# A change to a kernel

A Trainium2 kernel in raw Bass. Each change is traced through the code before it is run; then its result is given, and at the end why.

## The inputs

From the reference program:

~~~python
D_MODEL = 1024
BATCH = 1
SEQ = 512
DEPTH = 2
GRID_W = 64
CTX_LEN = 256
CONV_W = 1024
CONV_K = 3
N_HEADS = 8
N_KV_HEADS = 2
HEAD_DIM = 128
GROUP = N_HEADS // N_KV_HEADS
Q_BLOCK = 128
ROPE_THETA = 10000.0
ROPE_AXIS_DIM = HEAD_DIM // 2
ROPE_PAIRS = ROPE_AXIS_DIM // 2
ATTN_SCALE = HEAD_DIM ** -0.5
GLA_HEADS = 4
GLA_DK = D_MODEL // 2
GLA_DV = D_MODEL
GLA_DKH = GLA_DK // GLA_HEADS
GLA_DVH = GLA_DV // GLA_HEADS
GLA_RANK = 16
GLA_TAU = 16.0
GLA_CHUNK = 64
N_BRANCH = 3
EPS = 1e-6
IN_SPLITS = (CONV_W, CONV_W, CONV_W, CONV_W,
             N_HEADS * HEAD_DIM, N_KV_HEADS * HEAD_DIM, N_KV_HEADS * HEAD_DIM,
             N_HEADS * HEAD_DIM,
             GLA_DK, GLA_DK, GLA_DV, GLA_RANK, GLA_RANK, GLA_DV,
             N_BRANCH * D_MODEL)
IN_WIDTH = sum(IN_SPLITS)
DEPTH_2 = 1
HEAD_DIM_2 = 64
A_HEADS = 4
A_VDIM = 2 * HEAD_DIM_2
B_HEADS = 8
B_KV_HEADS = 2
B_WINDOW = 128
C_HEADS = 8
C_KV_HEADS = 2
CMP_BLOCK = 32
CMP_STRIDE = 16
CMP_HIDDEN = 256
def setup_inputs(seed=0):
    out = dict(first_inputs(seed))
    for name, value in second_inputs(seed + 1).items():
        if name != "x":
            out[name + "_2"] = value
    return out
def setup_inputs(seed=0):
    import zlib
    import numpy as np
    out = dict(_drawn_inputs(seed))
    spreads = {}
    factors = {'g_post': 3.087,
     'q_norm_g': 8.0,
     'k_norm_g': 8.0,
     'b_decay_fwd': 8.0,
     'b_decay_bwd': 8.0,
     'gla_norm_g': 7.551,
     'b_gate': 8.0,
     'sinks_2': 50.693,
     'qk_gain_2': 3.066,
     'diff_subln_2': 4.12}
    for name, (base, spread) in spreads.items():
        noise = np.random.default_rng([zlib.crc32(name.encode()), seed]).standard_normal(out[name].shape)
        drawn = base * np.exp(spread * noise) if base else spread * noise
        out[name] = __import__('jax').numpy.asarray(drawn.astype(out[name].dtype))
    for name, factor in factors.items():
        out[name] = (out[name] * factor).astype(out[name].dtype)
    return out
~~~

## The kernel

This version passes the check below. Parts that the changes do not touch are left out, as marked.

~~~python
from contextlib import ExitStack, contextmanager
import numpy as np
import concourse.bass as bass
from concourse import mybir
F32 = mybir.dt.float32
F32R = mybir.dt.float32r
ACT = mybir.ActivationFunctionType
ALU = mybir.AluOpType
AX = mybir.AxisListType
ds = bass.ds
P = 128
D = 1024
KT = D // P
LAT, CTX = 512, 256
ALL = LAT + CTX
LT, CT = LAT // P, CTX // P
NT = LT + CT
DEPTH = 2
HEADS, HD = 8, 128
GHEADS, DK, DV = 4, 128, 256
# ... lines 21 to 60 left out
def constants():
    i = np.arange(P)
    c = {"ident": np.eye(P), "ones": np.ones((P, P)), "blk": (i[:, None] // 64 == i[None] // 64),
# ... lines 64 to 96 left out
for _n, _w in (("ident", P), ("ones", P), ("blk", P), ("anti", P), ("rot", P), ("cos", LAT), ("sin", LAT),
# ... lines 98 to 102 left out
def constants2():
    dist = LAT - 1 - np.arange(TOE)
    n = np.maximum(dist, 0)
    nf = np.maximum(n, 1).astype(np.float32)
    large = 16 + (np.log(nf / np.float32(16)) / np.float32(np.log(128 / 16)) * 16).astype(np.int32)
# ... lines 108 to 121 left out
        self.eng, self.sem, self.base, self.k = eng, sem, 0, 0
# ... lines 123 to 134 left out
class Turns:
# ... lines 136 to 141 left out
    def number(self):
        return self.k + self.add * self.size
    def next(self):
        self.k += 1
    def uses_of(self, slot):
        return (self.k - slot + self.size - 1) // self.size + self.add
# ... lines 148 to 156 left out
def two_blocks(nc, a, out, stop=None):
    ctx = ExitStack()
    with ctx:
        def sb(name, shape):
            return ctx.enter_context(nc.sbuf_tensor(name, shape, F32))
        def sem(name):
            return ctx.enter_context(nc.semaphore(name))
        rounded_twin = {}
        def sb_twins(name, shape, cuts=()):
            with nc.sbuf_tensor(name, shape, F32) as plain:
                pass
            edges = [0, *cuts, int(np.prod(shape[1:]))]
            rounded_twin[plain[:].tensor.name] = [
                (lo, hi, ctx.enter_context(nc.sbuf_tensor(f"{name}_parts{lo}", [P, hi - lo], F32R)))
                for lo, hi in zip(edges, edges[1:])]
            return plain
        def as_part(x):
            at = x.offset
            for lo, hi, twin in rounded_twin[x.tensor.name]:
                if lo <= at < hi:
                    return bass.AP(twin[:].tensor, at - lo, [[hi - lo, P]] + [list(d) for d in x.ap][1:])
# ... lines 178 to 191 left out
        ps = ctx.enter_context(nc.psum_tensor("ps", [P, 8 * 512], F32))
# ... lines 193 to 215 left out
        ident, ones, blk, anti, rot = (const(n) for n in ("ident", "ones", "blk", "anti", "rot"))
# ... lines 217 to 259 left out
        gkE = take(2, 8 * P)
# ... lines 261 to 322 left out
        def parts(hi, lo):
            return as_part(hi), as_part(lo)
# ... lines 325 to 340 left out
        def bank(b, n=512):
# ... lines 342 to 345 left out
        kturn, s_new = ps[:, 4 * 512 + P:4 * 512 + 2 * P], ps[:, 7 * 512 + DV:8 * 512]
        w_landed = [sem(f"w_landed{s}") for s in range(RING)]
        w_used = sem("w_used")
# ... lines 349 to 354 left out
        pair_free = [sem(f"pair_free{s}") for s in range(2)]
# ... lines 356 to 359 left out
        sq_ready, sq_used, ms_done, rs_ready = sem("sq_ready"), sem("sq_used"), sem("ms_done"), sem("rs_ready")
        cond_tanh, cond_ready, z_tanh, mod_read = sem("cond_tanh"), sem("cond_ready"), sem("z_tanh"), sem("mod_read")
        scores_done, max_done, exp_done, prob_done = (sem(n) for n in ("scores_done", "max_done", "exp_done", "prob_done"))
        turned, pT_ready, pv_done, head_out = (sem(n) for n in ("turned", "pT_ready", "pv_done", "head_out"))
        qsq_ready, qms_done, qms_read, qrs_ready = (sem(n) for n in ("qsq_ready", "qms_done", "qms_read", "qrs_ready"))
        qn_ready, rot_done, rot_read, q_ready = (sem(n) for n in ("qn_ready", "rot_done", "rot_read", "q_ready"))
        za_tanh, za_silu = sem("za_tanh"), sem("za_silu")
        wd_zero, wd_in = sem("wd_zero"), sem("wd_in")
        dec_done, dec_ln, la_ready = sem("dec_done"), sem("dec_ln"), sem("la_ready")
        sum_done, e_ready, qk_ready, att_done = (sem(n) for n in ("sum_done", "e_ready", "qk_ready", "att_done"))
# ... lines 370 to 376 stand in the diff
        relb_ready = sem("relb_ready")
        in2, tab2_turned, rows_done, rows_kept = sem("in2"), sem("tab2_turned"), sem("rows_done"), sem("rows_kept")
        rows_mm, lam_sum, w1_in, hid_ready, hid_done = (sem(n) for n in ("rows_mm", "lam_sum", "w1_in", "hid_ready", "hid_done"))
        tk_twice = sem("tk_twice")
        hx_ready, gelu_arg, gelu_tanh = sem("hx_ready"), sem("gelu_arg"), sem("gelu_tanh")
        bias_even, bias_odd = sem("bias_even"), sem("bias_odd")
        sq2_ready, ms2_done, rs2_ready = sem("sq2_ready"), sem("ms2_done"), sem("rs2_ready")
        n2_ready, scores2, max2, exp2 = sem("n2_ready"), sem("scores2"), sem("max2"), sem("exp2")
        prob2_ready, turned2, pT2_ready, pv2 = sem("prob2_ready"), sem("turned2"), sem("pT2_ready"), sem("pv2")
        sqA_ready, msA_done, rsA_ready, nA_ready = sem("sqA_ready"), sem("msA_done"), sem("rsA_ready"), sem("nA_ready")
# ... lines 387 to 392 left out
        for i in range(4):
            pT_use = 7 * i
            for kind, g, subs in (("A", 0, ("c",)), ("B", 0, ("b",)), ("B", 1, ("b",)),
                                  ("C", 0, ("sel", "win", "cmp")), ("C", 1, ("sel", "win", "cmp"))):
                for sub in subs:
                    for qt in range(LT):
                        lo = max(qt - 1, 0) * P if kind == "B" else 0
                        w = NB2 if sub == "cmp" else (qt + 1) * P - lo
                        for part in ("c0", "c1") if sub == "c" else (sub,):
                            heads2.append(dict(i=i, kind=kind, g=g, qt=qt, sub=part, lo=lo, w=w, turn=turns2,
# ... lines 403 to 424 left out
        def row(buf, j, lo=0, hi=None):
            if isinstance(j, int):
                return buf[:, j, lo:hi]
            return buf[:, ds(j, 1), lo:hi].rearrange("p a n -> p (a n)")
# ... lines 429 to 461 left out
        def fill_edges(l, i):
            steps, places = KT * GLA_FILL[l][i], GLA_PLACES[l][i]
            edges = [-(-steps * p // places) for p in range(places + 1)]
            return edges + [steps] * (2 * NT + 1 - places)
# ... lines 466 to 468 left out
        GU = [gla_units(l) for l in range(DEPTH)]
        NU = 2 * NT
        F_BASE = [0, GHEADS * GU[0][1]]
        QU = [NT, LT]
        U_BASE = [0, HEADS * NT]
# ... lines 474 to 477 left out
        def _(sp):
            tiles = Turns(RING)
            def load(src, kt=KT, m=P):
                if not (isinstance(tiles.number(), int) and tiles.number() < RING):
                    sp.wait_ge(w_used, tiles.number() + 1 - RING)
# ... lines 483 to 518 left out
            def bring_x(before, n, kept, used=None):
                if before:
                    sp.wait_ge(phase, 3 * phases_to(before))
                else:
                    sp.wait_ge(w_used, used)
                for h in range(2):
                    sp.wait_ge(x_kept[h], 16 * kept)
# ... lines 526 to 533 left out
            for l in range(DEPTH):
# ... lines 535 to 605 left out
                for s in range(8):
                    if s == 4:
                        bring_x("branch0_0" if l == 0 else None, ALL, l + 1, tiles.number() - 4)
# ... lines 609 to 621 left out
            def load_halves(c, i):
                sp.wait_ge(w_used, tiles.number() + 1 - RING)
# ... lines 624 to 642 left out
            for b in range(3):
                wbr = a["w_branch_2"][0, b]
                with sp.Fori(0, KT // 2) as i, tiles.loop(i, KT // 2, 4):
                    for s in range(2):
# ... lines 647 to 650 left out
                        else:
                            sp.wait_ge(w_used, tiles.number() + 1 - RING)
# ... lines 653 to 657 left out
            for s in range(8):
                if s == 4:
                    bring_x(None, LAT, 3, tiles.number() - 4)
# ... lines 661 to 673 left out
        def _(pool):
            tiles, splits = Turns(RING), Turns(RING)
            v = nc.gpsimd
            def split(kt=KT, m=P):
                s, h = tiles.slot(), splits.slot()
                pool.wait_ge(w_landed[s], tiles.earlier() * 32 + 32)
                pool.wait_ge(w_used, tiles.number() + 1 - RING)
                raw = ring[:, s, 0:kt, 0:m]
                hi = rounded_tile(h)[:, 0:kt, 0:m]
                v.tensor_tensor(hi, raw, ones[:, 0:m].unsqueeze(1).to_broadcast([P, kt, m]), ALU.mult).then_inc(w_rounded, 1)
                pool.wait_ge(w_rounded, splits.number() + 1)
                v.tensor_tensor(ringR[:, s, 0:kt, 0:m], raw, hi.bitcast(F32), ALU.subtract).then_inc(w_split, 1)
# ... lines 686 to 716 left out
        def _(pe):
# ... lines 718 to 725 left out
            def all_read():
                for s in range(2):
                    pe.wait_ge(pair_free[s], uses.uses_of(s))
            def begin_tile():
                pe.wait_ge(w_split, splits.number() + 1)
                pe.wait_ge(pair_free[uses.slot()], uses.earlier())
# ... lines 732 to 734 left out
            def end_tile(last):
                last.then_inc(w_used, 1)
# ... lines 737 to 743 left out
            def tile_step(w, s, src, k, lo, hi, kt=KT, m=P):
                return product_of_parts(pair(s)[0:m, lo:hi], [t[:, k, 0:m] for t in w], [x[:, k, lo:hi] for x in src],
                                        k == 0, k == kt - 1)
            def turned_tile(src, n=ALL, kt=KT, m=P, rows=None, between={}):
                w, s = begin_tile()
                for lo, hi in spans(n):
                    for k in range(kt):
                        if rows is not None and lo == 0:
                            pe.wait_ge(rows[0], rows[1] + k + 1)
                        last = tile_step(w, s, src, k, lo, hi, kt, m)
                        if lo == 0:
# ... lines 755 to 757 left out
            def token_tile(nt=NT, m=P):
                w, s = begin_tile()
                for t in range(nt):
# ... lines 761 to 765 left out
            def two_token_tiles(nt, between={}):
                assert splits.slot() == tiles.slot()
                pe.wait_ge(w_split, splits.number() + 2)
                pe.wait_ge(pair_free[uses.slot()], uses.earlier())
                first = uses.slot()
                uses.next()
                s = tiles.slot()
                two = slice(0, 4, 3) if s == 3 else slice(s, s + 2)
                w = whi[:, two], ringR[:, two]
                for t in range(nt):
                    if t == LT:
                        pe.wait_ge(pair_free[uses.slot()], uses.earlier())
                        uses.next()
                    at = (first + t // LT) % 2 * 1024 + t % LT * 256
                    o = ps[:, at:at + 256].rearrange("p (a m) -> p a m", a=2)
# ... lines 781 to 786 stand in the diff
                for _ in range(2):
                    tiles.next()
                    splits.next()
            parts_made, made_h = [0], [0]
            def square_sum(f, n):
                pe.wait_ge(sq_ready, norms[0] * KT + f + 1)
                for lo, hi in spans(n):
                    last = mm(bank(4, 1024)[:, lo:hi], ones, sqb[:, f % 2, lo:hi], f == 0, f == KT - 1)
                last.then_inc(sq_used, 1)
                if f == KT - 1:
# ... lines 797 to 808 left out
            for j in range(3):
                n = N_ROWS[j]
                nc.tensor.transpose(bank(4 + j, n), tab[j][0:n, :], ident[0:n, 0:n]).then_inc(par_turned, 1)
            for f in range(KT):
                pe.wait_ge(pair_free[uses.slot()], uses.earlier())
                for t in range(NT):
                    last = nc.tensor.transpose(pair(uses.slot())[:, t * P:(t + 1) * P],
                                               y_in[:, t, f * P:(f + 1) * P], ident)
# ... lines 817 to 827 left out
            for l in range(DEPTH):
                n = ALL if l == 0 else LAT
                qu = QU[l]
                if l == 0:
                    mean_square(ALL)
                    pe.wait_ge(cond_ready, DEPTH)
                    with pe.Fori(0, 2) as i, tiles.loop(i, 2, 4), uses.loop(i, 2, 4):
                        for _ in range(4):
                            pe.wait_ge(w_landed[tiles.slot()], tiles.earlier() * 32 + 32)
                            pe.wait_ge(pair_free[uses.slot()], uses.earlier())
# ... lines 838 to 840 left out
                            last.then_inc(w_used, 1)
# ... lines 842 to 864 left out
                def norm_mm(c, m, free=None):
                    pe.wait_ge(qsq_ready, c + 1)
                    pe.wait_ge(*(free or (rot_read, c)))
                    for lo, hi in spans(m):
                        last = mm(bank(4, 1024)[:, lo:hi], ones, qsq[:, lo:hi], True, True)
# ... lines 870 to 881 left out
                def step(h):
                    kv, last_head = h // 4, h + 1 == HEADS
                    q, nq = qT[:, h % 2], qT[:, (h + 1) % 2]
                    u0 = U_BASE[l] + h * qu
                    hn = HEADS * l + h
                    c = nb + 3 + h
                    def scores(t):
                        if t == 0:
                            pe.wait_ge(q_ready, c)
                        pe.wait_ge(prob_done, u0 + t)
# ... lines 892 to 897 left out
                    def turn(t, free):
                        pe.wait_ge(prob_done, u0 + t + 1)
                        pe.wait_ge(*free)
                        for s in range(NT if t < LT else CT):
                            x = nc.tensor.transpose(bank(4, 1024)[:, s * P:(s + 1) * P],
                                                    prob[:, t % 2, s * P:(s + 1) * P], ident)
                        x.then_inc(turned, 1)
                    steps = KT * len(spans(n))
                    def fill(parts_):
                        for _, k0, k1 in parts_:
                            if k0 == 0:
                                begin_tile()
                            w, s = this_tile(), uses.slot()
                            for k in range(k0, k1):
                                last = tile_step(w, s, hP, k % KT, *spans(n)[k // KT])
                            if k1 == steps:
                                end_tile(last)
                    table = FILL_LAST[l] if last_head else FILL[l]
                    for t in range(qu):
                        before, after = table[t]
                        scores(t)
                        fill(before)
                        free = (pT_ready, u0 + t) if t else (head_out, hn)
# ... lines 921 to 926 left out
                        fill(after)
                        turn(t, free)
                    fill(table[qu][0])
                    pe.wait_ge(pT_ready, u0 + qu)
# ... lines 931 to 937 left out
                for h in range(HEADS):
                    step(h)
# ... lines 940 to 944 left out
                if phase_end(f"branch1_{l}"):
                    return
                turned_tile(hP, ALL, m=32)
                all_read()
                units, nf = GU[l]
                turned_tile(hP, n)
                def head(i):
                    last_head = i + 1 == GHEADS
                    hh = i + GHEADS * l
                    u0 = hh * NU
                    f0 = i * nf + F_BASE[l]
                    fillers, edges = gla_fillers(l, i), fill_edges(l, i)
                    room = 1 if n == ALL else 2
                    def fill(p):
                        for step in range(edges[p], edges[p + 1]):
                            at, k = divmod(step, KT)
                            if k == 0:
                                pe.wait_ge(w_split, splits.number() + 1)
                                pe.wait_ge(gate_tanh, gates_out[0] + sum(b is not None for b in fills[:len(fills) + 1 - room]))
                                pe.wait_ge(zz_done, z_out[0] + sum(b is None for b in fills[:len(fills) + 1 - room]))
                                fills.append(fillers[at][0])
                            o = pair(0, 1024) if room == 1 else bank(1 - len(fills) % 2)
                            for lo, hi in spans(n):
                                last = product_of_parts(o[:, lo:hi], [t[:, k] for t in this_tile()],
                                                        [x[:, k, lo:hi] for x in hP], k == 0, k == KT - 1)
                            if k == KT - 1:
                                last.then_inc(w_used, 1)
                                tiles.next()
                                splits.next()
                    def decays():
                        pe.wait_ge(wd_in, 64 * (l + 1))
                        pe.wait_ge(grs_ready, hh * 2)
                        pe.wait_ge(s_ready, u0)
                        for d in range(2):
                            for t in range(NT):
                                last = mm(bank(4 + 2 * d, 1024)[:, t * P:(t + 1) * P], gr[0:33, t * P:(t + 1) * P],
                                          gwd[0:33, d, i * P:(i + 1) * P], True, True)
                        last.then_inc(dec_done, 1)
                    two_token_tiles(NT, {1: [decays]})
                    turned_tile(hP)
# ... lines 985 to 991 stand in the diff
                        for c, at, w in pieces:
                            for h in range(2):
                                last = mm(bank(c, w), gla_parts[h][:, d, t], sums_part[:, d, at:at + w], h == 0, h == 1)
                        last.then_inc(sum_done, 1)
# ... lines 996 to 1001 stand in the diff
                            for lv in range(LEVELS):
                                mm(bank(5, 1024)[:, lv * P:(lv + 1) * P], gkE[:, j % 2, lv * P:(lv + 1) * P],
                                   gqE[:, j % 3, (lv + 1) * P:(lv + 2) * P], True, True)
                            mm(bank(5, 1024)[:, 7 * P:8 * P], gk[:, t * P:(t + 1) * P], gq[:, t * P:(t + 1) * P],
                               True, True).then_inc(att_done, 1)
                    def outputs(j):
                        d, t, full, _, f = units[j]
                        if full:
                            pe.wait_ge(s_ready, u0 + j)
                            pe.wait_ge(att_ready, f0 + f + 1)
                            pe.wait_ge(o_read, f0 + f)
                            for v in range(2):
                                mm(bank(7, DV)[:, v * P:(v + 1) * P], gS[:, d, v * P:(v + 1) * P], gqE[:, j % 3, 0:P],
                                   True, False)
                                last = mm(bank(7, DV)[:, v * P:(v + 1) * P], gv[:, t, v * P:(v + 1) * P], gatt[:, f % 2],
                                          False, True)
                            last.then_inc(o_done, 1)
# ... lines 1019 to 1041 stand in the diff
                            last = mm(bank(4, 1024)[:, lo:hi], ones, gsq[:, v, lo:hi], v == 0, v == 1)
                    last.then_inc(gms_done, 1)
                for i in range(GHEADS):
                    head(i)
                gates_out[0] += 2 * KT
                z_out[0] += KT
                if phase_end(f"gla{l}"):
                    return
                branch(n)
                if phase_end(f"branch2_{l}"):
# ... lines 1052 to 1069 left out
            for w_ in range(2):
                for lo, hi in ((0, 512), (512, TOE)):
                    last = mm(pair(w_)[0:20, lo:hi], relb[0:BUCKETS + 1, 0:20], onehot[0:BUCKETS + 1, w_, lo:hi], True, True)
# ... lines 1073 to 1086 left out
            for kv in range(2):
                nc.tensor.transpose(bank(6 + kv, 16), posrow[0:16, kv], ident[0:16, 0:16]).then_inc(tab2_turned, 1)
            if phase_end("kv2"):
                return
            for kv in range(2):
                for g in range(2):
                    for r in range(2):
                        last = mm(bank(2 * kv + g)[r * 64:(r + 1) * 64], ident[:, g * 64:(g + 1) * 64], tk[:, kv], True, True)
# ... lines 1095 to 1122 left out
            def scores(n):
# ... lines 1124 to 1135 left out
                k = kc[g:g + 64, u["g"] * NB2:(u["g"] + 1) * NB2] if u["sub"] == "cmp" else k[:, u["lo"]:u["lo"] + u["w"]]
                mm(b, q, k, True, True).then_inc(scores2, 1)
            def turn(n):
# ... lines 1139 to 1145 left out
                if u["sub"] == "cmp":
                    last = nc.tensor.transpose(bank(4 + tn % 2)[0:NB2, 0:P], src[:, 0:NB2], ident)
                else:
                    for k in range(u["w"] // P):
                        last = nc.tensor.transpose(bank(4 + tn % 2)[:, k * P:(k + 1) * P], src[:, k * P:(k + 1) * P], ident)
                last.then_inc(turned2, 1)
            def values(i, kind, g, step, per):
# ... lines 1153 to 1155 left out
                if step == 0:
# ... lines 1157 to 1174 left out
                for args in sum(steps[step * per:(step + 1) * per], []):
                    last = mm(*args)
                if (step + 1) * per >= len(steps):
                    last.then_inc(pv2, 1)
            def fill(i):
                at, k = divmod(fill_steps[0], KT)
                if k == 0:
                    pe.wait_ge(w_split, splits.number() + 1)
                    pe.wait_ge(rs2_ready, fill_event(at % 4, i))
                w = this_tile()
                last = product_of_parts(bank(2), [t[:, k] for t in w], [x[:, k, 0:LAT] for x in hP], k == 0, k == KT - 1)
                if k == KT - 1:
                    last.then_inc(w_used, 1)
                    tiles.next()
                    splits.next()
                fill_steps[0] += 1
# ... lines 1191 to 1194 left out
            for n in range(4 * NS2 + 3):
# ... lines 1196 to 1205 left out
                if i < 3:
                    for _ in range(FILL_AT.count(m % 10)):
                        fill(i)
# ... lines 1209 to 1232 left out
            with pe.Fori(0, 4) as i, tiles.loop(i, 4, 8), uses.loop(i, 4, 2), splits.loop(i, 4, 8):
                for _ in range(2):
                    pe.wait_ge(pair_free[uses.slot()], uses.earlier())
                    for f in range(4):
                        pe.wait_ge(w_split, splits.number() + 1)
# ... lines 1238 to 1241 left out
                        last.then_inc(w_used, 1)
# ... lines 1243 to 1247 left out
            for t in range(LT):
                if t >= 2:
                    pe.wait_ge(out_copied, t - 1)
                for f in range(KT):
                    last = nc.tensor.transpose(pair(uses.slot(), 1024)[:, f * P:(f + 1) * P], xT[:, f, t * P:(t + 1) * P], ident)
# ... lines 1253 to 1256 left out
        def _(act):
# ... lines 1258 to 1267 left out
            def product():
                act.wait_ge(w_used, tiles.number() + 1)
                return uses.slot()
            def release(ins):
                ins.then_inc(pair_free[uses.slot()], 1)
# ... lines 1273 to 1277 left out
            def last_read():
                k = uses.k - 1
                act.wait_ge(pair_free[k % 2], k // 2 + 1 + uses.add)
            def log_and_exp_table():
                nc.scalar.preload_act_table_set("natural_log_exp_and_others")
            def inverse_root(dst, lnbuf, src, count, sem_read=None):
                ins = do(lnbuf, src, ACT.Ln, scale=1.0 / count, bias=eps)
                if sem_read is None:
                    own(ins)
                    own.settle()
                else:
# ... lines 1289 to 1295 stand in the diff
                    act.wait_ge(sq_used, c - 1)
                do(sqb[:, f % 2, 0:dst_n], src, ACT.Square).then_inc(sq_ready, 1)
            def root_of_squares(n):
                norms[0] += 1
                log_and_exp_table()
                act.wait_ge(sq_used, norms[0] * KT)
                inverse_root(rs[:, 0:n], lnb[:, 0:n], bank(4, n), D).then_inc(rs_ready, 1)
            def squares(src, n, new=False):
                for f in range(KT):
                    if new:
                        rows_in[0] += 1
                        act.wait_ge(x_new, rows_in[0])
# ... lines 1308 to 1313 left out
            def round_input(dst, n, keeps=True):
                kept[0] += keeps
                for f in range(KT):
                    normed[0] += 1
                    act.wait_ge(h_ready, normed[0])
                    if keeps:
                        act.wait_ge(x_kept[f // 4], 16 * kept[0])
                    do(dst[:, f, 0:n], hT[:, f, 0:n], ACT.Copy).then_inc(h_hi, 1)
            def scale_input(l):
                kept[0] += 1
                for f in range(KT):
                    act.wait_ge(h_scaled, KT * l + f + 1)
                    for k, (lo, hi) in enumerate(spans(ALL)):
                        own(do(hT[:, f, lo:hi], hT[:, f, lo:hi], ACT.Identity, scale=scale1[:, f, k:k + 1],
                               bias=mods[:, 24 * l + f, k:k + 1]))
                    act.wait_ge(x_kept[f // 4], 16 * kept[0])
# ... lines 1330 to 1334 left out
            for f in range(KT):
                act.wait_ge(x_turned, f + 1)
                do(xT[:, f, :], pair(uses.slot()), ACT.Copy).then_inc(pair_free[uses.slot()], 1)
# ... lines 1338 to 1351 left out
            for l in range(DEPTH):
                n = ALL if l == 0 else LAT
                qu = QU[l]
                if l == 0:
                    for k in range(DEPTH):
                        act.wait_ge(cond_ready, k)
                        do(cond_t, par[k][:, R_C:R_C + 16], ACT.Tanh, scale=0.5).then_inc(cond_tanh, 1)
                    squares(xT, ALL)
                    skip(8)
                    act.wait_ge(mods_ready, 1)
                else:
# ... lines 1363 to 1370 stand in the diff
                    p = product()
                    act.wait_ge(qms_done, c)
                    do(qsq[:, 0:m], pair(p, m), ACT.Square).then_inc(qsq_ready, 1)
                    skip()
                def root_tile(c, m):
                    if c - nb >= 3:
                        log_and_exp_table()
                    act.wait_ge(qms_done, c + 1)
                    act.wait_ge(qn_ready, c)
                    inverse_root(qrs[:, 0:m], qln[:, 0:m], bank(4, m), HD, (qms_read, c + 1)).then_inc(qrs_ready, 1)
# ... lines 1381 to 1387 left out
                def step(h):
                    last_head = h + 1 == HEADS
                    u0 = U_BASE[l] + h * qu
                    hn = HEADS * l + h
                    c = nb + 3 + h
                    def exp(t):
                        w = ALL if t < LT else CTX
                        act.wait_ge(max_done, u0 + t + 1)
                        do(bank(6, w), bank(6, w), ACT.Exp, scale=HD ** -0.5, bias=stat[:, t % 2, 1:2],
                           accum_out=stat[:, t % 2, 2:3]).then_inc(exp_done, 1)
                    def copy(t):
                        act.wait_ge(turned, u0 + t + 1)
# ... lines 1400 to 1407 left out
                    for t in range(qu):
# ... lines 1409 to 1414 left out
                        if t == (GATE_AT_LAST if last_head else GATE_AT)[l]:
                            p = product()
                            keep_gate(1, h, pair(p, n), n)
                            act.sem_inc(pair_free[p], 1)
                            skip()
                    p = product()
# ... lines 1421 to 1423 left out
                for h in range(HEADS):
                    step(h)
# ... lines 1426 to 1430 left out
                p = product()
                do(gr[0:32, :], pair(p)[0:32, :], ACT.Copy).then_inc(pair_free[uses.slot()], 1)
# ... lines 1433 to 1437 left out
                units, nf = GU[l]
                def queries():
                    p = product()
                    release(do(gq[:, 0:n], pair(p, n), ACT.Copy, scale=DK ** -0.5))
                def head(i):
                    last_head = i + 1 == GHEADS
                    hh = i + GHEADS * l
                    u0 = hh * NU
                    fillers, edges = gla_fillers(l, i), fill_edges(l, i)
                    room = 1 if n == ALL else 2
                    filled = [0]
                    def fill_out(p):
                        while (filled[0] + 1) * KT <= edges[p + 1] and filled[0] < len(fillers):
                            b, f = fillers[filled[0]]
                            product()
# ... lines 1453 to 1469 left out
                        own.settle()
                        own(do(gtmp[:, d], gtmp[:, d], ACT.Exp, scale=-1.0))
                        own.settle()
                        do(gtmp[:, d], gtmp[:, d], ACT.Ln, bias=one).then_inc(dec_ln, 1)
                    copy_values(gv)
                    p = product()
                    release(do(gk, pair(p), ACT.Copy))
                    def exponentials(j):
                        act.wait_ge(sum_done, u0 + j + 1)
                        e = gE if units[j][2] else gE[:, 0:9:8]
# ... lines 1480 to 1490 stand in the diff
                    yh = y[:, 2 * i:2 * i + 2, 0:n]
                    do(gsq[:, :, 0:n], yh, ACT.Square).then_inc(gsq_ready, 1)
                    if not last_head:
                        queries()
                    log_and_exp_table()
                    act.wait_ge(gms_done, hh + 1)
                    inverse_root(gtmp[:, 0, 0:n], gtmp[:, 1, 0:n], bank(4, n), DV, (grs_ready, hh * 2 + 1))\
                        .then_inc(grs_ready, 1)
                queries()
                for i in range(GHEADS):
# ... lines 1501 to 1506 left out
                def gates_of_conv():
                    p = product()
# ... lines 1509 to 1511 left out
                    p = product()
                    do(bcopy[:, 0:n], pair(p, n), ACT.Copy).then_inc(pair_free[p], 1)
# ... lines 1514 to 1536 left out
                for f in range(KT):
                    p = product()
# ... lines 1539 to 1567 left out
            def tokens_out(dst):
                p = product()
# ... lines 1570 to 1573 left out
            def normed2(c):
                p = product()
# ... lines 1576 to 1578 left out
            def two_out(*dst):
                product()
# ... lines 1581 to 1584 left out
            for kv in range(2):
                p = product()
# ... lines 1587 to 1593 left out
            p = product()
# ... lines 1595 to 1623 left out
            def copy(n):
# ... lines 1625 to 1633 left out
                else:
                    k0 = pT_slot(u["use"]) + u["lo"] // P
# ... lines 1636 to 1640 left out
            for n in range(4 * NS2):
# ... lines 1642 to 1646 left out
                if i < 3 and m % 10 == 7:
                    product()
# ... lines 1649 to 1665 left out
            def gate2():
                p = product()
# ... lines 1668 to 1688 left out
            for f in range(FF // P):
                p = product()
# ... lines 1691 to 1707 left out
        def _(dve):
# ... lines 1709 to 1719 left out
            def product():
                dve.wait_ge(w_used, tiles.number() + 1)
                return uses.slot()
            def release(ins):
                ins.then_inc(pair_free[uses.slot()], 1)
# ... lines 1725 to 1729 left out
            def all_read():
                for s in range(2):
                    dve.wait_ge(pair_free[s], uses.uses_of(s))
            def last_read():
                k = uses.k - 1
                dve.wait_ge(pair_free[k % 2], k // 2 + 1 + uses.add)
# ... lines 1736 to 1758 left out
            def branch(b, l, n, by_rows=False):
# ... lines 1760 to 1762 left out
                for f in range(KT):
                    p = product()
# ... lines 1765 to 1793 left out
            for l in range(DEPTH):
# ... lines 1795 to 1799 left out
                if l == 0:
# ... lines 1801 to 1807 left out
                    for b in range(2):
                        for q in range(4):
                            weigh_mods(b, b, (2 * q, 2 * q + 1))
                            p = product()
# ... lines 1812 to 1842 left out
                def norm_tile(c, dst, g, m):
                    s = uses.slot()
                    dve.wait_ge(qrs_ready, c + 1)
                    stt(dst[:, 0:m], pair(s, m), g, qrs[:, 0:m], ALU.mult, ALU.mult).then_inc(pair_free[s], 1)
# ... lines 1847 to 1867 left out
                def step(h):
                    last_head = h + 1 == HEADS
                    u0 = U_BASE[l] + h * qu
# ... lines 1871 to 1873 left out
                    def maximum(t):
                        w = ALL if t < LT else CTX
                        st = stat[:, t % 2]
                        dve.wait_ge(scores_done, u0 + t + 1)
# ... lines 1878 to 1880 left out
                    def normalise(t):
                        w = ALL if t < LT else CTX
                        st = stat[:, t % 2]
                        dve.wait_ge(exp_done, u0 + t + 1)
                        own(v.reciprocal(st[:, 3:4], st[:, 2:3]))
                        own.settle()
                        if t >= 2:
                            dve.wait_ge(turned, u0 + t - 1)
# ... lines 1889 to 1901 left out
                    p = product()
                    dve.wait_ge(za_tanh, hn + 1)
                    dve.wait_ge(head_out, hn)
                    stt(zsi[:, 0:n], zth[:, 0:n], 1.0, pair(p, n), ALU.add, ALU.mult).then_inc(pair_free[p], 1)
# ... lines 1906 to 1910 left out
                for h in range(HEADS):
                    step(h)
# ... lines 1913 to 1924 left out
                units, nf = GU[l]
                skip()
                def head(i):
                    hh = i + GHEADS * l
                    u0 = hh * NU
                    f0 = i * nf + F_BASE[l]
                    fillers, edges = gla_fillers(l, i), fill_edges(l, i)
                    room = 1 if n == ALL else 2
                    filled = [0]
                    def fill_out(p):
                        while (filled[0] + 1) * KT <= edges[p + 1] and filled[0] < len(fillers):
# ... lines 1936 to 1949 left out
                        v.tensor_tensor(gla_parts[1][:, d].rearrange("p t m -> p (t m)"), gtmp[:, d],
                                        gla_parts[0][:, d].rearrange("p t m -> p (t m)").bitcast(F32),
                                        ALU.subtract).then_inc(la_ready, 1)
                    own(v.memset(gS, 0.0))
                    for s in range(2):
                        k = uses.k - 1 - s
                        dve.wait_ge(pair_free[k % 2], k // 2 + 1 + uses.add)
                    def decayed(j):
                        d, t, full = units[j][:3]
                        q_, k_ = (x[:, t * P:(t + 1) * P].unsqueeze(1).to_broadcast([P, 8, P]) for x in (gq, gk))
# ... lines 1960 to 1965 stand in the diff
                            own(v.tensor_tensor(gqE[:, j % 3].rearrange("p (l t) -> p l t", l=8), gE[:, 0:8], q_, ALU.mult))
                            ins = v.tensor_tensor(gkE[:, j % 2].rearrange("p (l t) -> p l t", l=8), gE[:, 1:9], k_, ALU.mult)
                        else:
                            ins = v.tensor_tensor(gkE[:, j % 2, 7 * P:8 * P], gE[:, 8], gk[:, t * P:(t + 1) * P], ALU.mult)
                        ins.then_inc(qk_ready, 1)
                    def mask(j):
                        d, t, full, seen, f = units[j]
                        if not full:
                            return
                        dve.wait_ge(att_done, f0 + f + 1)
                        dve.wait_ge(att_ready, f0 + f)
                        v.tensor_tensor(gam, bank(5, 1024).rearrange("p (l t) -> p l t", l=8), pairs[:, d],
                                        ALU.mult).then_inc(masked, 1)
                        dve.wait_ge(masked, f0 + f + 1)
                        dve.wait_ge(o_done, f0 + max(f - 1, 0))
                        v.tensor_reduce(gatt[:, f % 2], gam.rearrange("p l t -> p t l"), AX.X, ALU.add).then_inc(att_ready, 1)
                    def keep(j):
                        d, t, full, seen, f = units[j]
                        dve.wait_ge(s_done, u0 + j + 1)
                        if full:
                            dve.wait_ge(o_done, f0 + f + 1)
                            ts_ = slice(t * P, (t + 1) * P)
                            dst = y[:, 2 * i:2 * i + 2, ts_]
                            o_ = bank(7, DV).rearrange("p (a t) -> p a t", a=2)
                            if seen:
                                dve.wait_ge(o_read, f0 + f)
                                v.tensor_tensor(dst, dst, o_, ALU.add).then_inc(o_read, 1)
                            else:
                                v.tensor_copy(dst, o_).then_inc(o_read, 1)
                        own.settle()
                        dve.wait_ge(s_ready, u0 + j)
# ... lines 1997 to 2005 stand in the diff
                    keep(NU - 1)
                    dve.wait_ge(grs_ready, hh * 2 + 2)
                    for a_ in range(2):
                        dst = row(y, 2 * i + a_, 0, n)
                        ins = stt(dst, dst, par[l][:, R_GLAG + a_:R_GLAG + a_ + 1], gtmp[:, 0, 0:n], ALU.mult, ALU.mult)
                        if a_ == 0:
                            own(ins)
                        else:
                            ins.then_inc(gla_out, 1)
                    own.settle()
# ... lines 2016 to 2032 left out
                edges = (0, LAT + 1, LAT + 2, LAT + 2 + CTX + 1)
                for e in edges:
# ... lines 2035 to 2037 left out
                def conv_row(i):
                    if l == 0:
                        weigh_mods(i + 2, 0, range(4))
                    p = product()
                    dve.wait_ge(z_tanh, i + KT * l + 1)
                    last_read()
                    stt(tmp[:, 0:n], tha[:, 0:n], 1.0, pair(p, n), ALU.add, ALU.mult).then_inc(pair_free[p], 1)
# ... lines 2045 to 2050 left out
                    p = product()
                    last_read()
                    for at, o, w in stretches:
# ... lines 2054 to 2057 left out
                        else:
                            ins.then_inc(pair_free[p], 1)
                    dve.wait_ge(pair_free[p], uses.earlier() + 1)
# ... lines 2061 to 2069 left out
                    p = product()
                    own.settle()
                    v.tensor_tensor(row(y, i, 0, n), tmp[:, 0:n], pair(p, n), ALU.mult).then_inc(pair_free[p], 1)
# ... lines 2073 to 2102 left out
                for f in range(KT):
                    own(v.tensor_tensor(y[:, f, 0:n], y[:, f, 0:n], rs[:, 0:n], ALU.mult))
                    own.settle()
                    for k, (lo, hi) in enumerate(spans(n)):
                        ins = stt(xT[:, f, lo:hi], y[:, f, lo:hi], gpost[:, f, k:k + 1], xT[:, f, lo:hi], ALU.mult, ALU.add)
                        if hi < n:
# ... lines 2109 to 2262 left out
            for b in range(2):
                with dve.Fori(0, KT // 2) as i, tiles.loop(i, KT // 2, 4), uses.loop(i, KT // 2, 4), \
                        own.loop(i, KT // 2, 2):
                    for s in range(2):
                        skip()
                        p = product()
# ... lines 2269 to 2283 left out
            for f in range(KT):
                skip()
                p = product()
# ... lines 2287 to 2302 left out
            with dve.Fori(0, 2) as i, tiles.loop(i, 2, 4), uses.loop(i, 2, 4):
                for s in range(4):
                    product()
# ... lines 2306 to 2308 left out
            for f in range(FF // P):
                u = bank(2 * product())
# ... lines 2311 to 2313 left out
                hi, rest = uP[0][f].bitcast(F32), uP[1][f]
                if len(rest.shape) == 3:
                    hi, u = (x.rearrange("p (a n) -> p a n", a=2) for x in (hi, u))
                release(v.tensor_tensor(rest, u, hi, ALU.subtract))
            if phase_end("up"):
                return
            with dve.Fori(0, 4) as i, tiles.loop(i, 4, 8), uses.loop(i, 4, 2):
                for s in range(2):
                    for _ in range(3):
                        tiles.next()
                    dve.wait_ge(w_used, tiles.number() + 1)
# ... lines 2325 to 2347 left out
~~~

## The check

Each version is built for the chip and then run in the instruction-level simulator with its race detector on. The run must end, and the outputs must be finite and agree with the reference within bounds. A version can fail by a data race, a semaphore race, a deadlock, NaN or inf, wrong values, a read of memory that it has not written, or a refusal by the build. The simulator fills memory that was never written with NaN and refuses most reads of bytes that still belong to an earlier tile.

## Change 1, to the kernel above

~~~diff
--- before.py
+++ after.py
@@ -370,7 +370,7 @@
         att_ready, k_turned, kN_ready = sem("att_ready"), sem("k_turned"), sem("kN_ready")
         o_done, o_read, s_done, s_ready = sem("o_done"), sem("o_read"), sem("s_done"), sem("s_ready")
         gsq_ready, gms_done, grs_ready, gla_out = (sem(n) for n in ("gsq_ready", "gms_done", "grs_ready", "gla_out"))
-        masked = sem("masked")
+        masked, values_half = sem("masked"), sem("values_half")
         gate_tanh, gate_kept = sem("gate_tanh"), sem("gate_kept")
         zf_tanh, zz_done = sem("zf_tanh"), sem("zz_done")
         gin_landed, acc_made = [sem(f"gin_landed{s}") for s in range(4)], sem("acc_made")
@@ -781,6 +781,8 @@
                     for k in range(KT):
                         last = product_of_parts(o, [x[:, k, t * P:(t + 1) * P] for x in hP], [z[:, :, k, :] for z in w],
                                                 k == 0, k == KT - 1)
+                    if nt > LT and t == LT - 1:
+                        last.then_inc(values_half, 1)
                     for extra in between.get(t, ()):
                         extra()
                 last.then_inc(w_used, 2)
@@ -985,7 +987,6 @@
                     def exponents(j):
                         d, t, full = units[j][:3]
                         pe.wait_ge(qk_ready, u0 + j)
-                        pe.wait_ge(kN_ready, u0 + j)
                         pe.wait_ge(la_ready, hh * 2 + d + 1)
                         pieces = [(2 + c, c * 512, w) for c, w in ((0, 512), (1, 512), (2, P))] if full else \
                             [(2, 0, P), (4, 8 * P, P)]
@@ -996,6 +997,7 @@
                     def levels(j):
                         d, t, full, _, f = units[j]
                         pe.wait_ge(qk_ready, u0 + j + 1)
+                        pe.wait_ge(kN_ready, u0 + j)
                         nc.tensor.transpose(kturn, gkE[:, j % 2, 7 * P:8 * P], ident).then_inc(k_turned, 1)
                         if full:
                             pe.wait_ge(masked, f0 + f)
@@ -1019,23 +1021,24 @@
                         pe.wait_ge(kN_ready, u0 + j + 1)
                         pe.wait_ge(s_ready, u0 + j)
                         mm(s_new, gkN[:, j % 2], gv[:, t], True, True).then_inc(s_done, 1)
+                    pe.wait_ge(pair_free[1], uses.uses_of(1))
+                    exponents(0)
                     all_read()
-                    exponents(0)
                     fill(0)
                     for j in range(NU):
-                        levels(j)
                         if j + 1 < NU:
                             exponents(j + 1)
+                        levels(j)
                         fill(j + 1)
                         if j:
                             outputs(j - 1)
-                    outputs(NU - 1)
                     if not last_head:
                         pe.wait_ge(qk_ready, u0 + NU)
-                        pe.wait_ge(masked, f0 + nf)
                         pe.wait_ge(gate_tanh, gates_out[0] + sum(b is not None for b in fills))
                         pe.wait_ge(zz_done, z_out[0] + sum(b is None for b in fills))
                         turned_tile(hP, n)
+                    outputs(NU - 1)
+                    pe.wait_ge(masked, f0 + nf)
                     pe.wait_ge(gsq_ready, hh + 1)
                     for lo, hi in spans(n):
                         for v in range(2):
@@ -1289,7 +1292,7 @@
                     ins.then_inc(sem_read[0], 1)
                     act.wait_ge(*sem_read)
                 return do(dst, lnbuf, ACT.Exp, scale=-0.5)
-            rows_in, kept = [0], [0]
+            rows_in, kept, halves = [0], [0], [0]
             def square_row(f, src, dst_n):
                 c = norms[0] * KT + f
                 if f >= 2:
@@ -1363,8 +1366,12 @@
                     squares(xT, ALL, new=True)
                 scale_input(l)
                 def copy_values(dst):
-                    product()
+                    halves[0] += 1
                     for lo, hi in ((0, LT), (LT, NT)):
+                        if lo:
+                            act.wait_ge(w_used, tiles.number() + 1)
+                        else:
+                            act.wait_ge(values_half, halves[0])
                         src = pair(uses.slot(), (hi - lo) * 256)
                         release(do(dst[:, lo:hi], src.rearrange("p (t m) -> p t m", m=256), ACT.Copy))
                 def square_tile(c, m):
@@ -1480,11 +1487,11 @@
                         do(e, e, ACT.Exp).then_inc(e_ready, 1)
                     exponentials(0)
                     for j in range(NU):
+                        if j + 1 < NU:
+                            exponentials(j + 1)
                         act.wait_ge(k_turned, u0 + j + 1)
                         act.wait_ge(s_done, u0 + max(j - 1, 0))
                         do(gkN[:, j % 2], kturn, ACT.Copy).then_inc(kN_ready, 1)
-                        if j + 1 < NU:
-                            exponentials(j + 1)
                         fill_out(j + 1)
                     act.wait_ge(s_done, u0 + NU)
                     act.wait_ge(o_read, (i + 1) * nf + F_BASE[l])
@@ -1960,6 +1967,7 @@
                         dve.wait_ge(e_ready, u0 + j + 1)
                         dve.wait_ge(s_done, u0 + max(j - 2, 0))
                         dve.wait_ge(s_ready, u0 + max(j - 2, 0))
+                        dve.wait_ge(k_turned, u0 + max(j - 1, 0))
                         e = 0 if d else P - 1
                         own(v.tensor_copy(gdec[:, j % 3:j % 3 + 1], gE[:, 0, e:e + 1]))
                         if full:
@@ -1997,9 +2005,9 @@
                         stt(gS[:, d], gS[:, d], gdec[:, j % 3:j % 3 + 1], s_new, ALU.mult, ALU.add).then_inc(s_ready, 1)
                     decayed(0)
                     for j in range(NU):
-                        mask(j)
                         if j + 1 < NU:
                             decayed(j + 1)
+                        mask(j)
                         if j:
                             keep(j - 1)
                         fill_out(j + 1)
~~~

### Trace

1. The hunks in diff order.
 - Semaphore `values_half` is added.
 - `two_token_tiles`: with `nt > LT`, the last product of t = 3 increments `values_half`.
 - `exponents(j)` loses `pe.wait_ge(kN_ready, u0 + j)`; it writes banks 2, 3, 4.
 - `levels(j)` gains that wait before the transpose into `kturn`.
 - PE loop: `exponents(0)` waits only for pair 1, `exponents(j + 1)` precedes `levels(j)`, and `outputs(NU - 1)` and the `masked` wait follow the query tile.
 - ACT gets a `halves` counter, and `copy_values` waits per half.
 - ACT loop: `exponentials(j + 1)` precedes the `kturn` copy.
 - `decayed(j)` gains a `k_turned` wait.
 - DVE loop: `decayed(j + 1)` precedes `mask(j)`.

2. Value halves. `at = (first + t // LT) % 2 * 1024 + ...` puts t = 0..3 in the first pair and t = 4, 5 in the other. ACT's first copy waits `values_half >= halves[0]`, and only PE increments it. Matmuls complete in program order, so the t = 3 increment covers t = 0..2. The copy reads the first pair's two banks while PE writes the other pair's. The second copy waits on `w_used`, raised by 2 after t = 5. The `decays` extra at t = 1 writes banks 4 to 7 only. Is `gv` overwritten too early? ACT has already passed `o_read, (i + 1) * nf` and `s_done, u0 + NU` of the previous head, so its readers are finished.

3. `exponents(0)` before `all_read()`. It writes banks 2, 3 and the start of bank 4. `pair_free[1]` covers banks 2 and 3. `la_ready` follows ACT's reading of the decay products in banks 4 to 7. Pair 0 is first written in `fill(0)`, after `all_read()`.

4. `gkE[:, j % 2]`. `decayed(2)` (DVE trip j = 1) overwrites slot 0, read by `levels(0)`. The added wait demands `k_turned >= u0 + 1`, which covers the transpose. The level products are covered by `mask(0)`'s `att_done` wait in trip 0 when the unit is full. A non-full unit has only the transpose. At j = 7, `decayed(8)` waits for `k_turned >= u0 + 7`, the transpose of unit 6, the last user of slot 0. That hazard is ordered.

5. `gqE[:, j % 3]` and `gdec`. `decayed(5)` writes slot 2, last used by unit 2. Its waits are `s_done >= u0 + 3`, after `outputs(2)`, and `s_ready >= u0 + 3`, after `keep(2)`. For the last, `decayed(11)` needs both at u0 + 9, the end of unit 8, which also had slot 2.

6. Deadlock? In PE trip 5, `exponents(6)` needs `qk_ready >= u0 + 6`, from `decayed(5)` in DVE trip 4. That needs `e_ready >= u0 + 6`, from `exponentials(5)` at the top of ACT trip 4, and that needs `exponents(5)` in PE trip 4. `k_turned >= u0 + 4` comes from PE trip 3. `s_ready >= u0 + 3` comes from `keep(2)` in DVE trip 3. Every edge points back a trip, with no cycle. At j = 0, `exponents(1)` needs only `decayed(0)`, issued before the loop.

7. The bytes of `kturn`. It is `ps[:, 4 * 512 + P:4 * 512 + 2 * P]`, columns 2176 to 2303, in bank 4. `levels(j)` now waits for `kN_ready >= u0 + j`, so the previous copy has read these bytes.

8. Bank 4 itself. The full pieces of `exponents` end with `(2 + 2, 2 * 512, P)` and the short form has `(4, 8 * P, P)`; both write columns 2048 to 2175, the same bank and all four quadrants. What separates that write from ACT's copy out of `kturn`? Run j = 1:
 - PE trip 0 issues `exponents(1)`, then `levels(0)`, whose transpose raises `k_turned` to u0 + 1. ACT may then start the copy of unit 0, raising `kN_ready` to u0 + 1 at its end.
 - PE trip 1 starts with `exponents(2)`. It waits for `qk_ready >= u0 + 2` and `la_ready`. `qk_ready` comes from `decayed(1)`, which needs `exponentials(1)`. ACT now issues that before the copy of unit 0. `decayed(1)` also asks only `k_turned >= u0`.
 - No `outputs` call has run, so its `kN_ready` wait has not intervened.
 So `qk_ready` says nothing about the copy, and PE may write bank 4 while ACT reads it. The removed `kN_ready` wait ordered this pair.

9. Can the fill between supply the order? `fill(1)` waits on `gate_tanh` and `zz_done` only when k is 0, and in general for earlier fillers. `fill_edges` involves tables left out, so it may help in some trips. The opposite overlap does not depend on an intervening fill. In trip j, PE issues `exponents(j + 1)` and directly `levels(j)`. `sum_done` lets ACT run `do(e, e, ACT.Exp)` over the nine blocks of those sums. Before the transpose, `levels(j)` waits only for `qk_ready >= u0 + j + 1`, already met before `exponents(j + 1)`, and `kN_ready >= u0 + j`. Neither waits for `e_ready >= u0 + j + 2`. The transpose writes bank 4 while ACT reads and writes the ninth block in bank 4. The declaration of `gE` is left out, but `e` has the ninth block at index 8, matching `(4, 8 * P, P)`.

10. Is sharing the bank with disjoint columns harmless? The Trainium skill's page "PSUM — Partial Sum Buffer" says TensorE writing and ScalarE reading or writing one bank and quadrant at once raises a collision, even on disjoint columns, and that guarding must be by bank and quadrant. In the old order, `levels(j)` came after `decayed(j)` had finished with `gE`, and `exponents(j + 1)` waited for the copy; both overlaps were shut.

11. The tail. `turned_tile(hP, n)` keeps its `qk_ready >= u0 + NU` wait, so pair 1 is no longer used by `gE`. The square sums into banks 4 and 5 follow `outputs(NU - 1)`, which waits for `kN_ready >= u0 + NU`, and the `masked` wait. That region is clean.

12. Weighing. Halves, rotating buffers, wait cycle and tail hold. Bank 4 does not: from the first trip of the first head, PE's `kturn` transpose and ACT's exponential of the next unit are unordered, and so are the next sums and the `kturn` copy. The bytes differ, so values would probably survive in a purely byte-based view, which is the remaining way to pass. The forecast is a PSUM bank conflict reported as a data race.

Verdict before the run: it fails with a data race (chance of passing: 17 in 100).

### Result

The version failed with a data race.

~~~text
PsumBankConflict: PSUM bank conflict (core 0): Activation READ(ps) and the earlier PE WRITE(ps) both use PSUM bank 4, partitions 0-31, and nothing orders them: the earlier instruction is PE instruction #2658 and engine Activation is only synchronized with PE instructions through #2657.
Prior Instruction I-5144 :  PE Matmult wait:S[kN_ready]>=0 out=[dt.float32@ps_set+2176:[[4096, 128], [1, 128]]] in=[dt.float32@con_set:[[6016, 128], [1, 128]], dt.float32@arena_set+24192:[[27712, 128], [1, 128]]] start_tensor_calc=True stop_tensor_calc=True is_transpose=True tile_size=(128, 128) tile_position=(0, 0)  update:S[k_turned]++1
Current Instruction I-19033 : ACT Activation wait:S[sum_done]>=2 out=[dt.float32@ps_set+1024:[[4096, 128], [1, 1152]]] in=[dt.float32@ps_set+1024:[[4096, 128], [1, 1152]], 0, 1, 0] func=ActivationFunctionType.Exp  update:S[e_ready]++1
~~~

## Trying a fix

Step 9 found this. I-5144 is `levels(0)`'s transpose at `ps_set+2176`, bank 4, PE instruction #2658. I-19033 is `exponentials(1)`, waiting for `sum_done` 2 over 1152 columns from 1024, whose last block is in bank 4. Synchronization reaches only #2657, from `exponents(1)`.

~~~diff
--- before.py
+++ after.py
@@ -988,4 +988,5 @@
                         d, t, full = units[j][:3]
                         pe.wait_ge(qk_ready, u0 + j)
+                        pe.wait_ge(kN_ready, u0 + max(j - 1, 0))
                         pe.wait_ge(la_ready, hh * 2 + d + 1)
                         pieces = [(2 + c, c * 512, w) for c, w in ((0, 512), (1, 512), (2, P))] if full else \
@@ -998,6 +999,4 @@
                         d, t, full, _, f = units[j]
                         pe.wait_ge(qk_ready, u0 + j + 1)
-                        pe.wait_ge(kN_ready, u0 + j)
-                        nc.tensor.transpose(kturn, gkE[:, j % 2, 7 * P:8 * P], ident).then_inc(k_turned, 1)
                         if full:
                             pe.wait_ge(masked, f0 + f)
@@ -1007,4 +1006,7 @@
                             mm(bank(5, 1024)[:, 7 * P:8 * P], gk[:, t * P:(t + 1) * P], gq[:, t * P:(t + 1) * P],
                                True, True).then_inc(att_done, 1)
+                        pe.wait_ge(qk_ready, u0 + min(j + 2, NU))
+                        pe.wait_ge(kN_ready, u0 + j)
+                        nc.tensor.transpose(kturn, gkE[:, j % 2, 7 * P:8 * P], ident).then_inc(k_turned, 1)
                     def outputs(j):
                         d, t, full, _, f = units[j]
~~~

The transpose now follows `decayed(j + 1)`, hence the exponential and every DVE read of `gE`; the next sums follow the `kturn` copy. Level products still run early, and `k_turned` now covers them for reuse of `gkE`. `decayed(j + 1)` needs only the transpose of unit j - 1, so no wait cycle appears. The remaining risk is a second hazard in the halves, the tail or the left-out fill code that this race hid. Chance of passing: 82 in 100.

The patched version passed the check.

The run confirms that the patched orders close the reported race; the patched version was not run on a chip. The patch cures the fault. It gives up overlapping unit j's transpose with the next exponential and decay, but keeps the level products early. "needs only the transpose of unit j - 1" is false: `decayed(j + 1)` also waits for `e_ready`, `s_done` and `s_ready`. There is still no cycle, since none of these needs the transpose of unit j. No run tested the restored wait in `exponents` alone.

## Why change 1 failed

The deciding rule is order by bank and quadrant, not by address; it stands in the message and in the Trainium skill's "PSUM — Partial Sum Buffer". Before the change, each transpose preceded the next sums, which waited for its copy. That page measures TensorE writes against ScalarE accesses as collisions with wrong reads or dropped writes, so an overlap could give wrong data on a chip (not run).

The trace in hindsight. The forecast was right. Step 9 decided it and names the reported pair; step 10 gives the rule.

Step 6, "Every edge points back a trip", is false: in its own chain DVE trip 4 waits on ACT trip 4, which waits on PE trip 4. There is still no cycle, because within a trip they run PE, ACT, DVE. Its "`exponents(1)` needs only `decayed(0)`" omits `la_ready`.

Step 12 dates both overlaps "from the first trip"; in the first head the sums against the copy can first meet in trip 1, as `exponents(2)` against the copy of unit 0.

Step 8's pair is not named by the message; the patched version orders it through the `kN_ready` wait for u0 + max(j - 1, 0) in `exponents(j)`. The trace does not name a third overlap: `decayed(j + 1)` on DVE reads the ninth block in bank 4 too, so a wait of the transpose on `e_ready` alone would have left it open. The patched `qk_ready` wait covers both engines.

Step 3 lets `la_ready` cover the decay products in banks 4 to 7. The wait is for `hh * 2 + d + 1`, so for a unit with d = 0 it counts one direction only, and `decays` puts d = 0 in banks 4 and 5 and d = 1 in banks 6 and 7. The sums of `exponents(0)` need only bank 4 of these.

Steps 3 and 9 touched left-out ACT and table lines. The result settles that disjoint columns of bank 4 conflict.

To carry over. When a software pipeline is reordered or a wait moves past a matmul group, map each PSUM operand to its banks and check that any two accesses of the same bank and quadrant by different engines among PE, ACT and DVE are ordered, even on disjoint columns and even if both are reads.
